# A change to a kernel

A Trainium2 kernel in raw Bass. Each change is traced through the code before it is run; then its result is given, and at the end why.

## The inputs

From the reference program:

~~~python
D_MODEL = 1024
BATCH = 1
SEQ = 512
DEPTH = 2
GRID_W = 64
CTX_LEN = 256
N_MIXERS = 2
N_A_LAYERS = (DEPTH + 1) // 2
N_B_LAYERS = DEPTH // 2
CHUNK = 64
EPS = 1e-6
N_MOD = 6
A_HEADS = 8
A_DK = D_MODEL // 16
A_DV = D_MODEL // 8
A_PROJ = 2 * A_HEADS * A_DK + 2 * A_HEADS * A_DV + 4 * A_HEADS
CONV_W = 5
B_HEADS = 8
B_DK = D_MODEL // B_HEADS
B_DV = D_MODEL // B_HEADS
B_PROJ = 2 * B_HEADS * B_DK + 2 * B_HEADS * B_DV
ROPE_BASE = 10000.0
N_EXPERTS = 16
EXPERT_FF = D_MODEL
CAPACITY_FACTOR = 2
DEPTH_2 = 1
MIX_WIDTH = D_MODEL
DA_HEADS = 4
DA_QK_DIM = 64
DA_V_DIM = 2 * DA_QK_DIM
DA_WIDTH = DA_HEADS * DA_V_DIM
GLA_HEADS = 4
GLA_V_DIM = 64
GLA_K_DIM = GLA_V_DIM // 2
GLA_WIDTH = GLA_HEADS * GLA_V_DIM
GLA_GATE_RANK = 16
GLA_GATE_NORM = 16.0
GLA_CHUNK = 64
POOL_WINDOWS = (2, 4, 8, 16)
POOL_GROUPS = 4
POOL_WIDTH = MIX_WIDTH - DA_WIDTH - GLA_WIDTH
POOL_GROUP_DIM = POOL_WIDTH // POOL_GROUPS
DA_Q_COLS = DA_HEADS * 2 * DA_QK_DIM
DA_V_COLS = DA_WIDTH
def setup_inputs(seed=0):
    out = dict(first_inputs(seed))
    for name, value in second_inputs(seed + 1).items():
        if name != "x":
            out[name + "_2"] = value
    return out
def setup_inputs(seed=0):
    import zlib
    import numpy as np
    out = dict(_drawn_inputs(seed))
    spreads = {}
    factors = {'norm_mix_g': 4.553,
     'norm_ffn_g': 4.888,
     'mlstm_conv_b': 8.0,
     'mlstm_igate_b': 8.0,
     'mlstm_head_norm_g': 5.833,
     'ret_group_norm_g': 8.0,
     'lambda_vecs_2': 5.166,
     'gla_gate_b_2': 5.596}
    for name, (base, spread) in spreads.items():
        noise = np.random.default_rng([zlib.crc32(name.encode()), seed]).standard_normal(out[name].shape)
        drawn = base * np.exp(spread * noise) if base else spread * noise
        out[name] = jnp.asarray(drawn.astype(out[name].dtype))
    for name, factor in factors.items():
        out[name] = (out[name] * factor).astype(out[name].dtype)
    return out
~~~

## The kernel

This version passes the check below. Parts that the changes do not touch are left out, as marked.

~~~python
from contextlib import ExitStack
import numpy as np
import concourse.bass as bass
from concourse import mybir
F32 = mybir.dt.float32
U32 = mybir.dt.uint32
ACT = mybir.ActivationFunctionType
ALU = mybir.AluOpType
AX_X = mybir.AxisListType.X
P = 128
D = 1024
KT = D // P
LAT, CTX = 512, 256
TOK = LAT + CTX
LT, CT = LAT // P, CTX // P
TT = LT + CT
# ... lines 17 to 20 left out
A_DK, DV = 64, 128
CONV_W = 5
EXPERTS = 16
CAP_LAT, CAP_CTX = 2 * LAT // EXPERTS, 2 * CTX // EXPERTS
GROUP = 32
CHUNK_COLS = 256
# ... lines 27 to 44 left out
BOTH = ((0, LAT), (LAT, TOK))
LATENT = ((0, LAT),)
class Signals:
    AT_ONCE = 70
    over = []
    def __init__(self, nc, stage):
        self.nc, self.stage, self.by_name = nc, stage, {}
    def __getitem__(self, name):
        if name not in self.by_name:
            self.by_name[name] = self.nc.alloc_semaphore(f"{self.stage}_{name}")
        return self.by_name[name]
    def release(self):
        Signals.over.extend(self.by_name.values())
        if len(Signals.over) >= Signals.AT_ONCE:
            Signals.clear(self.nc)
    @staticmethod
    def clear(nc):
        nc.clear_and_free_semaphores(list(Signals.over))
        Signals.over.clear()
        nc.all_engine_barrier()
def keep_awake(pe, K, bank, n):
    for _ in range(n):
        pe.matmul(bank[:, 0:P], K.ident[:], K.ones[:], start=True, stop=True, skip_group_check=True)
class Steps:
    def __init__(self, eng, sem, at=0):
        self.eng, self.sem, self.at = eng, sem, at
    def __call__(self, ins):
        self.at += 1
        ins.then_inc(self.sem, 1)
        self.eng.wait_ge(self.sem, self.at)
# ... lines 75 to 79 left out
        self.sumsq = sb("sumsq", [P, TOK])
# ... lines 81 to 83 left out
        self.gain = sb("gain", [P, DEPTH, 2, 2, KT, 1])
        self.cond = sb("cond", [P, KT, 32])
        self.ident = sb("ident", [P, P])
        self.ones = sb("ones", [P, P])
        self.router = sb("router", [P, DEPTH, KT, EXPERTS])
        self.router_landed = nc.alloc_semaphore("router_landed")
    def col(self, name, n=0):
        return self.vec[:, VEC_AT[name] + n, :]
    def cols(self, name, n):
        at = VEC_AT[name]
        return self.vec[:, at:at + n, 0]
def square_sums(ctx, nc, K, name, parts, ready, sq=None, pairs=False, open_end=False):
    if sq is None:
        sq = ctx.enter_context(nc.sbuf_tensor(f"{name}_sq", [P, 2, TOK], F32))
    def squares(act, sig, c=None):
        if open_end:
            which = [u for u in (2 * c - 2, 2 * c - 1) if u >= 0]
        elif pairs:
            which = [u for u in ((2 * c - 2, 2 * c - 1) if c < len(parts) // 2 - 1 else range(2 * c - 2, 2 * c + 2)) if u >= 0]
        else:
            which = range(len(parts))
        for u in which:
            k, a, b = parts[u]
            ready(act, sig, u)
            if u >= 2:
                act.wait_ge(sig["sq_summed"], u - 1)
            act.activation(sq[:, u % 2, a:b], K.x[:, k, a:b], ACT.Square).then_inc(sig["sq_squared"], 1)
    def sums(pool, sig):
        step = Steps(pool, sig["sq_summed"])
        for u, (k, a, b) in enumerate(parts):
            pool.wait_ge(sig["sq_squared"], u + 1)
            if k == 0:
                step(pool.tensor_copy(K.sumsq[:, a:b], sq[:, u % 2, a:b]))
            else:
                step(pool.tensor_tensor(K.sumsq[:, a:b], K.sumsq[:, a:b], sq[:, u % 2, a:b], ALU.add))
    return squares, sums
class Feed:
    SLOTS = 4
    def __init__(self, nc, ctx, name, layers, slots=None):
        self.layers = layers
        self.first = [0]
        for w, _, _ in layers:
            self.first.append(self.first[-1] + w.shape[0])
        words = max(kt * cols for _, kt, cols in layers)
        self.slots = slots
        if slots is None:
            self.slots = ctx.enter_context(nc.sbuf_tensor(f"{name}_slots", [P, self.SLOTS, words], F32))
        self.sig = Signals(nc, name)
        self.landed = [self.sig[f"landed_{s}"] for s in range(self.SLOTS)]
        self.at = 0
        self.asked = 0
    def place(self, g):
        layer = max(n for n in range(len(self.layers)) if self.first[n] <= g)
# ... lines 137 to 139 left out
    def slot(self, c, layer=None):
        layer = self.at if layer is None else layer
        _, kt, cols = self.layers[layer]
        return self.slots[:, (self.first[layer] + c) % self.SLOTS, 0:kt * cols].rearrange("p (k n) -> p k n", k=kt)
    def fill(self, sp, free, limit=None, layer=None):
        at = self.at if layer is None else layer
# ... lines 146 to 152 left out
    def wait(self, eng, c, layer=None):
        g = self.first[self.at if layer is None else layer] + c
        eng.wait_ge(self.landed[g % self.SLOTS], 16 * (g // self.SLOTS + 1))
    def done(self):
        self.at += 1
    def release(self):
        self.sig.release()
class Modulations:
    def __init__(self, nc, ctx, K, dram, sig, name, parts):
        sb = lambda n, s: ctx.enter_context(nc.sbuf_tensor(f"{name}_{n}", s, F32))
        pb = lambda n, s: ctx.enter_context(nc.psum_tensor(f"{name}_{n}", s, F32))
        self.K, self.dram, self.sig, self.parts = K, dram, sig, parts
        self.w = sb("ada_w", [P, KT, D])
        self.row = sb("ada_row", [P, D // 4])
        self.ps, self.ps_t = pb("ada_ps", [P, 512]), pb("ada_pst", [P, 512])
    def products(self, pe, n, landed):
        sig = self.sig
# ... lines 170 to 183 left out
    def finish(self, dve, n):
        sig, K = self.sig, self.K
        layer, part = self.parts[n]
        dve.wait_ge(sig["ada_turned"], n + 1)
        turned = self.ps_t[:, 0:2 * P].rearrange("p (b c r) -> p c b r", b=2, c=4)
        at = VEC_AT["ada_b"] + layer * 48 + part * KT
        bias = K.vec[:, at:at + KT, 0].rearrange("p (c b) -> p c b", b=2)
# ... lines 191 to 202 left out
class SideModulations(Modulations):
    PIECES = 4
    def __init__(self, nc, ctx, K, dram, sig, name, parts, room=None, rooms=None):
        sb = lambda n, s: ctx.enter_context(nc.sbuf_tensor(f"{name}_{n}", s, F32))
        self.K, self.dram, self.sig, self.parts = K, dram, sig, parts
        self.rooms = rooms or [(sb("ada_w", [P, 2, D])[:] if room is None else room).rearrange("p q (c n) -> p q c n", c=4)]
        self.row = sb("ada_row", [P, D // 4])
        self.bank = bank = ctx.enter_context(nc.psum_tensor(f"{name}_ada_ps", [P, 512], F32))
        self.ps, self.ps_t = bank[:, 0:256], bank[:, 256:512]
    def load(self, eng, m):
# ... lines 213 to 215 left out
        layer, part = self.parts[m // self.PIECES]
# ... lines 217 to 220 left out
        sig = self.sig
# ... lines 222 to 232 left out
    def turn(self, pe, n):
# ... lines 234 to 240 left out
class LateShift:
    CUTS = ((0, 4), (4, 6), (6, 8))
    def __init__(self, nc, K, dram, sixth, last):
        self.K, self.dram, self.sig, self.rooms = K, dram, Signals(nc, "late"), (sixth, last)
    def tile(self, k):
        return self.rooms[0][:, k] if k < 6 else self.rooms[1][:, k - 6]
    def load(self, eng):
# ... lines 248 to 253 left out
        sig = self.sig
# ... lines 255 to 268 left out
    def finish(self, dve):
        K = self.K
        dve.wait_ge(self.sig["turned"], 1)
        turned = self.ps_t.rearrange("p (b c r) -> p c b r", b=2, c=4)
        bias = K.cols("ada_b", KT).rearrange("p (c b) -> p c b", b=2)
        for r in range(2):
            ins = dve.tensor_tensor(K.mod[:, 0, r, 0:KT, 0].rearrange("p (c b) -> p c b", b=2), turned[:, :, :, r], bias, ALU.add)
        ins.then_inc(self.sig["made"], 1)
def first_stage(nc, K, dram, prefetch):
    sig = Signals(nc, "first")
    with ExitStack() as ctx:
# ... lines 280 to 282 left out
        root = K.total[:, 0:TT, 0]
        halves = ((0, KT // 2), (KT // 2, KT))
        with nc.Block() as block:
# ... lines 286 to 296 left out
            def _(act):
# ... lines 298 to 302 left out
                for k in range(KT):
                    if k % 4 == 0:
                        act.wait_ge(sig[f"x_{k // 4}"], 16)
                    act.activation(K.h[:, k], K.x[:, k], ACT.Square).then_inc(sig["squared"], 1)
                act.wait_ge(sig["summed"], 1)
                act.activation(K.sumsq[:], ps_q[:, 0:TOK], ACT.Copy).then_inc(sig["kept"], 1)
                act.wait_ge(sig["columns"], 1)
                act.activation(root, ps_c[:, 0:TT], ACT.Sqrt, bias=K.col("eps"), scale=1.0 / (32 * D)).then_inc(sig["root"], 1)
            @block.gpsimd
            def _(pool):
                pool.memset(K.ones[:], 1.0).then_inc(sig["ones"], 1)
            @block.tensor
            def _(pe):
                pe.wait_ge(sig["ones"], 1)
# ... lines 317 to 328 left out
                pe.wait_ge(sig["ident"], 16)
                mods.products(pe, 0, lambda k: pe.wait_ge(sig[f"w_{k // 4}"], 16) if k % 4 == 0 else None)
            @block.vector
            def _(dve):
                dve.memset(K.cond[:], 0.0).then_inc(sig["cleared"], 1)
                dve.wait_ge(sig["vec"], 16)
                dve.wait_ge(sig["root"], 1)
                dve.reciprocal(root, root)
                mods.evacuate(dve, 0)
    sig.release()
class Seven:
    FIRST, LATER, SPREAD = (1, 2, 5, 6, 7, 3, 4), (1, 6, 5, 7, 2, 3, 4), (1, 5, 2, 6, 7, 3, 4)
# ... lines 341 to 347 stand in the diff
        if prev:
            prev.next = self
            ps = prev.ps
        self.nc, self.K, self.feed, self.rhs, self.sums, self.evacuate = nc, K, feed, rhs, sums, evacuate
        self.make, self.by_token, self.mods, self.on_scalar = make, by_token, mods, on_scalar
        self.after, self.beside, self.limit, self.norm, self.awake, self.late = after, beside or {}, limit, norm, awake, late
        self.pair = by_token or cols == P
        self.half, self.hk = rhs.shape[2] // 2, kt // 2
        self.width = cols if self.pair else cols // 2
        self.groups = feed.layers[self.layer][0].shape[0] // (2 if self.pair else 1)
        self.per = self.half // P if by_token else 1
        self.items = [(g, t) for g in range(self.groups) for t in range(self.per)]
        self.N = self.width if by_token else self.half
        self.sig = Signals(nc, name)
        piece_at = ((1, 5, 9, 13), (21, 25, 29, 33)) if by_token else ((1, 3, 5, 8), (15, 17, 19, 22))
        self.piece_after = {divmod(at, 7): 4 * n + p for n in range(len(mods)) for p, at in enumerate(piece_at[n])}
        self.turned_in = {(3 * n + 2 if by_token else 2 * n + 1): n for n in range(len(mods))}
        self.lead = lead
# ... lines 366 to 375 stand in the diff
        self.side = SideModulations(nc, ctx, K, dram, self.sig, name, mods) if mods else None
        self.apart = isinstance(norm, Norm) and norm.given
        if norm:
            norm.begin(nc, ctx, self.sig, name, self.ps[:, 3:5].rearrange("p b n -> p (b n)"), self.ps[:, 5])
            if isinstance(norm, Norm) and norm.late:
                norm.late.borrow(self.side.row, self.side.bank)
        if late:
            late.begin(nc, ctx, self.sig, name)
    def order(self, c):
        if c == 0 and self.prev:
            return self.first_order or self.LATER
        if c in {c for c, _ in self.lead} or c == 0 and self.late:
            return self.SPREAD
        return self.FIRST if c == 0 else self.LATER
    def made(self, c, p):
        return self.issued.index((c, p)) + 1
    def done(self, c):
        return max(self.made(c, p) for p in range(1, 8))
# ... lines 394 to 400 stand in the diff
            return self.feed.slot(2 * g + i, self.layer)[:, rows, 0:self.width]
        return self.feed.slot(g, self.layer)[:, rows, i * self.width:(i + 1) * self.width]
    def bank(self, c, n):
        return self.ps[:, 6 if n == 3 else 3 * ((c + self.shift) % 2) + n, 0:self.N]
    def passed(self, eng, name, c):
        if c >= 0:
            eng.wait_ge(self.sig[name], c + 1)
        elif self.prev:
            eng.wait_ge(self.prev.sig[name], len(self.prev.items) + c + 1)
    def passed_u(self, eng, c, n):
        if c >= 0:
            eng.wait_ge(self.sig["u"], 2 * c + n)
        elif self.prev:
            eng.wait_ge(self.prev.sig["u"], 2 * (len(self.prev.items) + c) + n)
    def used(self, eng, g):
        if g >= 0:
            eng.wait_ge(self.sig["product"], self.done(self.per * (g + 1) - 1))
        elif self.prev:
            eng.wait_ge(self.prev.sig["product"], self.prev.done(self.prev.per * (self.prev.groups + g + 1) - 1))
    def second(self, c):
        return self.ps[:, 5, 0:self.N] if self.apart and c == 0 else self.bank(c, 0)
    def arrived(self, eng, g):
        for c in ((2 * g, 2 * g + 1) if self.pair else (g,)):
            self.feed.wait(eng, c, self.layer)
    def sync(self, sp):
        sig, feed, beside, limit = self.sig, self.feed, self.beside, self.limit
# ... lines 427 to 431 left out
        for c, (g, t) in enumerate(self.items):
            if "sync_with" in beside:
                beside["sync_with"](sp, c, lambda: sp.wait_ge(sig["product"], self.done(c - 1)))
# ... lines 435 to 438 left out
            if t == self.per - 1 and feed.asked < (limit or feed.first[-1]):
                sp.wait_ge(sig["product"], self.done(c))
# ... lines 441 to 443 left out
    def gpsimd(self, pool):
        if "gpsimd" in self.beside:
            self.beside["gpsimd"](pool, self.sig)
    def product(self, pe, c, p):
        sig, make, apart, K = self.sig, self.make, self.apart, self.K
        T1, T2, T3, T4 = self.sums
        g, t = self.items[c]
        A, B = self.A, self.B
        s1, s2, s4 = self.sums_of(g)
        b, w, x, begin = {1: (0, A(g, 0, 0), B(0, 0), True), 6: (3, s2, T2, True), 5: (1, s1, T1, True),
# ... lines 454 to 496 left out
        at = self.order(c).index(p)
        if (c, at) in self.piece_after:
# ... lines 499 to 503 left out
    def tensor(self, pe):
        if "tensor" in self.beside:
            self.beside["tensor"](pe, self.sig)
        awake_first, awake_end = self.awake
        if self.norm:
            self.norm.tensor(pe)
            keep_awake(pe, self.K, self.ps[:, 6], awake_first)
        for c, p in self.issued[len(self.lead):]:
            self.product(pe, c, p)
        if awake_end:
            pe.wait_ge(self.sig["u"], 2 * len(self.items) - 1)
            keep_awake(pe, self.K, self.ps[:, 6], awake_end)
    def scalar(self, act):
        sig, apart = self.sig, self.apart
# ... lines 518 to 540 left out
        sig, A = self.sig, self.A
# ... lines 542 to 550 left out
    def first_sum(self, dve):
        dve.tensor_tensor(self.sums[0], self.B(0, 1), self.B(0, 0), ALU.subtract).then_inc(self.sig["t"], 1)
    def vector(self, dve):
        sig, B, norm, per = self.sig, self.B, self.norm, self.per
        T1, T2, T3, T4 = self.sums
        first, fifth, U, V = self.first, self.fifth, self.U, self.V
        bank, made = self.bank, self.made
        step = Steps(dve, sig["dve"])
# ... lines 559 to 566 left out
        if self.late:
            self.late.wait(dve, KT - 1)
        if self.make:
# ... lines 570 to 572 left out
            dve.tensor_tensor(T2, B(1, 1), T1, ALU.subtract).then_inc(sig["t"], 1)
            dve.tensor_tensor(T3, B(1, 1), B(0, 1), ALU.subtract).then_inc(sig["t"], 1)
            dve.wait_ge(sig["t"], 2)
            dve.tensor_tensor(T4, B(1, 0), T2, ALU.subtract).then_inc(sig["t"], 1)
        if "vector" in self.beside:
            self.beside["vector"](dve, sig)
        for c, (g, t) in enumerate(self.items):
# ... lines 580 to 585 left out
            dve.wait_ge(sig["product"], made(c, 6))
            dve.wait_ge(sig["kept"], 2 * c + 1)
            self.passed(dve, "c21", c - 1)
            dve.tensor_tensor(U, bank(c, 3), first, ALU.add).then_inc(sig["u"], 1)
            dve.wait_ge(sig["kept"], 2 * c + 2)
            dve.wait_ge(sig["u"], 2 * c + 1)
            self.passed(dve, "c22", c - 1)
            dve.tensor_tensor(V, U, fifth, ALU.add).then_inc(sig["u"], 1)
            dve.wait_ge(sig["u"], 2 * c + 2)
            dve.wait_ge(sig["product"], made(c, 7))
            put(1, 1, bank(c, 2), V).then_inc(sig["c22"], 1)
            if self.late and c == 0:
                self.late.vector(dve)
            if c in self.turned_in:
                self.side.keep_row(dve, self.turned_in[c])
            if t == 0 and g + 1 < self.groups:
# ... lines 602 to 607 stand in the diff
            dve.wait_ge(sig["product"], made(c, 3))
            put(0, 1, bank(c, 1), U).then_inc(sig["c12"], 1)
            if c in self.turned_in:
                self.side.finish(dve, self.turned_in[c])
            dve.wait_ge(sig["product"], made(c, 4))
            put(1, 0, bank(c, 2), U).then_inc(sig["c21"], 1)
            if self.after:
                self.after(dve, sig, c)
    def release(self):
        self.feed.done()
        self.sig.release()
def in_turn(nc, *stages):
# ... lines 620 to 640 left out
    for S in stages:
        S.release()
def seven(nc, K, dram, name, feed, rhs, sums, evacuate, **how):
    with ExitStack() as ctx:
        in_turn(nc, Seven(nc, ctx, K, dram, name, feed, rhs, sums, evacuate, **how))
def four_sums(*rooms):
    out = []
    for room, n, half in rooms:
# ... lines 649 to 651 left out
def tails(K):
    return [t[:, k:k + 4, LAT:TOK] for t in (K.x, K.h) for k in (0, 4)]
def silu_behind(out, width):
    def first(act, n, a, b, psum):
        return act.activation(out[:, n, a:b], psum, ACT.Silu)
    def others(act, sig, c):
        act.wait_ge(sig["c12"], c + 1)
        act.activation(out[:, 2 * c, width // 2:width], out[:, 2 * c, width // 2:width], ACT.Silu)
        act.wait_ge(sig["c21"], c + 1)
        act.activation(out[:, 2 * c + 1, 0:width], out[:, 2 * c + 1, 0:width], ACT.Silu)
    return first, others
def add_into(out):
    return lambda dve, step, n, a, b, psum, extra: plus(dve, out[:, n, a:b], psum, extra)
# ... lines 665 to 668 left out
class Norm:
    def __init__(self, K, segments, gain, shift, given=False, late=None):
        self.K, self.segments, self.gain, self.shift, self.given, self.late = K, segments, gain, shift, given, late
        self.tiles = segments[-1][1] // P
    def begin(self, nc, ctx, sig, name, ps, columns):
        self.sig, self.ps, self.columns = sig, ps, columns
        sb = lambda n, s: ctx.enter_context(nc.sbuf_tensor(f"{name}_{n}", s, F32))
        self.root = sb("norm_root", [P, TT])
        self.diag = self.K.sumsq[:].rearrange("p (t i) -> p t i", i=P)
    def wait(self, eng, k):
        eng.wait_ge(self.sig["normed"], k + 1)
    def tensor(self, pe):
        K, sig = self.K, self.sig
        if not self.given:
            for t in range(self.tiles):
                mm = pe.matmul(self.columns[:, t:t + 1], K.sumsq[:, t * P:(t + 1) * P], K.ones[:, 0:1], start=True, stop=True)
            mm.then_inc(sig["norm_summed"], 1)
        pe.wait_ge(sig["norm_diag"], 1)
        for a, b in self.segments:
            mm = pe.matmul(self.ps[:, a:b], K.ones[:], self.K.sumsq[:, a:b], start=True, stop=True)
        mm.then_inc(sig["norm_spread"], 1)
        if self.late:
            self.late.tensor(pe)
    def scalar(self, act, meanwhile=None):
        K, sig = self.K, self.sig
        if not self.given:
            act.wait_ge(sig["norm_summed"], 1)
            act.activation(self.root[:, 0:self.tiles], self.columns[:, 0:self.tiles], ACT.Sqrt, bias=K.col("eps"),
                           scale=1.0 / D).then_inc(sig["norm_root"], 1)
# ... lines 698 to 708 left out
        K, sig, n = self.K, self.sig, self.tiles
# ... lines 710 to 727 left out
class DoubleNorm:
    def __init__(self, K, once):
        self.K, self.once = K, once
    def begin(self, nc, ctx, sig, name, ps, columns):
        self.sig, self.ps = sig, ps
        sb = lambda n, s: ctx.enter_context(nc.sbuf_tensor(f"{name}_{n}", s, F32))
        self.mean, self.s, self.gains = sb("norm_mean", [P, LT]), sb("norm_s", [P, LT]), sb("norm_gains", [P, KT, 1])
        self.diag = sb("norm_diag", [P, 2, LT, P])
    def wait(self, eng, k):
        eng.wait_ge(self.sig["normed"], k + 1)
    def tensor(self, pe):
        for n in range(2):
            pe.wait_ge(self.sig["norm_diag"], n + 1)
            pe.matmul(self.ps[:, n * LAT:(n + 1) * LAT], self.K.ones[:], self.diag[:, n].rearrange("p t i -> p (t i)"),
                      start=True, stop=True).then_inc(self.sig["norm_spread"], 1)
    def scalar(self, act):
        K, sig = self.K, self.sig
        act.wait_ge(sig["norm_mean"], 1)
        act.activation(self.s[:], self.mean[:], ACT.Sqrt, bias=K.col("eps"), scale=1.0 / D).then_inc(sig["norm_root"], 1)
        act.wait_ge(sig["norm_spread"], 2)
        act.activation(self.once[:], self.ps[:, LAT:2 * LAT], ACT.Copy).then_inc(sig["once"], 1)
    def vector(self, dve):
        K, sig = self.K, self.sig
        step = Steps(dve, sig["norm_dve"])
        r = K.total[:, 0:LT, 0]
        spread = lambda col: (K.ident[:].unsqueeze(1).to_broadcast([P, LT, P]), col.unsqueeze(2).to_broadcast([P, LT, P]))
        step(dve.tensor_tensor(self.mean[:], K.total[:, 0:LT, 1], r, ALU.mult))
        dve.tensor_tensor(self.mean[:], self.mean[:], r, ALU.mult).then_inc(sig["norm_mean"], 1)
        step(dve.tensor_tensor(self.gains[:, :, 0], K.cols("final_g", KT), K.cols("attn_norm_g", KT), ALU.mult))
        dve.wait_ge(sig["norm_root"], 1)
        step(dve.reciprocal(self.s[:], self.s[:]))
        step(dve.tensor_tensor(self.s[:], self.s[:], r, ALU.mult))
        dve.tensor_tensor(self.diag[:, 0], *spread(self.s[:]), ALU.mult).then_inc(sig["norm_diag"], 1)
        dve.tensor_tensor(self.diag[:, 1], *spread(r), ALU.mult).then_inc(sig["norm_diag"], 1)
        dve.wait_ge(sig["norm_spread"], 1)
        for k in range(KT):
# ... lines 764 to 769 stand in the diff
def sums_beside(ctx, nc, K, name, width, upto=KT):
    squares, sums = square_sums(ctx, nc, K, name, [(k, 0, width) for k in range(upto)],
                                lambda eng, sig, u: eng.wait_ge(sig["c12" if u % 2 == 0 else "c21"], u // 2 + 1), pairs=True,
                                open_end=upto < KT)
    return {"scalar": squares, "gpsimd": sums}
def add_gated(K, layer, part):
    def evacuate(dve, step, n, a, b, psum, extra):
        cuts = [a] + [LAT] * (a < LAT < b) + [b]
        for a0, b0 in zip(cuts, cuts[1:]):
            gate = K.mod[:, layer, int(a0 >= LAT), (3 * part + 2) * KT + n, :]
            xv = K.x[:, n, a0:b0]
            if extra is not None:
# ... lines 782 to 791 left out
def log_sigmoid_on_scalar(act, sig, key, y):
    act.wait_ge(sig[key + "_abs"], 1)
    act.activation(y, y, ACT.Exp, scale=-1.0).then_inc(sig[key + "_exp"], 1)
    act.wait_ge(sig[key + "_exp"], 1)
    act.activation(y, y, ACT.Ln, bias=1.0).then_inc(sig[key + "_log"], 1)
COPIES = 4
GATE, UP, DOWN = 0, 1, 2
def route(nc, K, dram, layer, nt, streams, sorting, sorting_landed, ids, shift_rows, xs, xs_made, next_gather,
          prefetch, prefetch_into_h):
    name = f"route{layer}"
    T = nt * P
    sig = Signals(nc, name)
    router = K.router[:, layer]
    with ExitStack() as ctx:
# ... lines 806 to 811 left out
        scaled = even[:, 0:len(streams) * KT * EXPERTS].rearrange("p (r k e) -> p r k e", k=KT, e=EXPERTS)
        offset = sb("offset", [EXPERTS, 2])
        aff = sb("aff", [P, nt, EXPERTS])
        root, top, total = sb("root", [P, nt]), sb("top", [P, nt]), sb("total", [P, nt])
        R = 2 * EXPERTS * COPIES
        G = nt // 2
        blocks = (slice(0, COPIES), slice(COPIES // 2, COPIES))
        at = len(streams) * KT * EXPERTS
# ... lines 820 to 827 left out
        at = (2 * LT + nt - LT) * GROUP
# ... lines 829 to 847 left out
        with nc.Block(no_gpsimd_drain=True) as block:
# ... lines 849 to 855 left out
            def _(pe):
# ... lines 857 to 879 left out
                def turn_h(u):
                    tt, half = units[u]
# ... lines 882 to 895 left out
                for r in range(len(streams)):
                    for k in range(KT):
                        q, half = k // 2, k % 2
# ... lines 899 to 925 left out
            def _(act):
                def gain(k):
                    for r, (t0, t1, _, _) in enumerate(streams):
                        ins = act.activation(K.h[:, k, t0 * P:t1 * P], K.x[:, k, t0 * P:t1 * P], ACT.Copy,
                                             scale=K.gain[:, layer, 1, r, k, :])
                    ins.then_inc(sig["gained"], 1)
# ... lines 932 to 1038 left out
                    dve.tensor_scalar(ids["rows"][:, groups], turned[0][:, groups], 4.0, K.col("quarter", r), ALU.mult,
                                      ALU.add).then_inc(sig["ids"], 1)
# ... lines 1041 to 1053 left out
    parts, at = [], 0
# ... lines 1055 to 1058 left out
class Experts:
    BESIDE = (((), (0, 1, 2), (3, 4, 11), (5, 6, 12)), ((0, 1, 2, 3, 4, 5, 6, 19), (10,), (11,), (12,)))
    def __init__(self, nc, K, dram, layer, room, slots):
        self.layer, self.room, self.SLOTS, self.dram = layer, room, slots, dram
        self.sig = Signals(nc, f"moe{layer}")
# ... lines 1064 to 1071 left out
        self.late = (slots - 1,) if layer == 1 else ()
# ... lines 1073 to 1075 left out
        order = [(0, GATE)]
# ... lines 1077 to 1086 left out
        at = self.slot(n)
        return self.homes[at] if at < self.SLOTS else self.guests[at - self.SLOTS]
    def wait(self, pe, n):
        slot, loads = self.landing[n]
        pe.wait_ge(self.landed[slot], 16 * loads)
    def load(self, sp, n, count=1):
        source, at = self.source[n], self.slot(n)
# ... lines 1094 to 1119 left out
        early = [n for part in self.BESIDE[self.layer] for n in part]
# ... lines 1121 to 1126 left out
def experts_stage(nc, K, dram, layer, segments, W):
# ... lines 1128 to 1130 left out
    G = ns // GROUP
# ... lines 1132 to 1134 left out
    QUARTER = D // 4
# ... lines 1136 to 1138 left out
    with ExitStack() as ctx:
# ... lines 1140 to 1145 left out
        sig = W.sig
        sorting = sb("sorting", [P, 2 + 3 * EXPERTS])
        rows = K.sumsq[:].rearrange("p (g n) -> p g n", g=G) if both else sb("rows", [P, G, QUARTER])[:]
# ... lines 1149 to 1158 left out
        with ExitStack() as sub:
            sbs = lambda n, s: sub.enter_context(nc.sbuf_tensor(f"{name}_{n}", s, F32))
# ... lines 1161 to 1465 left out
                        dve.tensor_tensor(weigh[:, :, 1], K.cols("final_g", KT), K.cols("final_g", KT),
                                          ALU.mult).then_inc(sig["weigh"], 1)
# ... lines 1468 to 1530 left out
    rows = slice(32 * d, 32 * d + HEADS)
# ... lines 1532 to 1568 left out
        for n, u, rows in ((0, 0, gate_rows[:, 0]), (0, 1, gate_rows[:, 2]), (1, 0, weights[:, 1])):
# ... lines 1570 to 1586 left out
        for kind, (t, bias) in enumerate(((ig, "ig_b"), (fg, "fg_b"))):
# ... lines 1588 to 1614 left out
        dve.sem_inc(sig["rows"], 1)
# ... lines 1616 to 1637 left out
def mlstm_values(nc, K, dram, feed, qk, v, o, gate_rows, gate_tok, gate_w, gate_w_landed, chunks, o_slots):
    _, kt, cols = feed.layers[feed.at]
    pairs = feed.chunks() * TT // 2
    BUFFERS = 3
    sig = Signals(nc, "v")
# ... lines 1643 to 1652 left out
        product = lambda u: ps[:, u % BUFFERS].rearrange("p (m n) -> p m n", m=2)
# ... lines 1654 to 1730 left out
def convolve(K, qk, conv, dve, sig, c, before=0):
# ... lines 1732 to 1755 left out
    sig = chunks["sig"]
# ... lines 1757 to 1768 left out
    sig, E = chunks["sig"], chunks["E"]
    act.wait_ge(sig["masked"], h + 1)
    for t in tiles:
        at = slice(t * P, (t + 1) * P)
# ... lines 1773 to 1776 left out
    sig, W = chunks["sig"], chunks["W"]
# ... lines 1778 to 1782 left out
    sig, E, W, decay = (chunks[n] for n in ("sig", "E", "W", "decay"))
# ... lines 1784 to 1800 left out
        half = lambda h: slice(A_DK * (h % 2), A_DK * (h % 2 + 1))
# ... lines 1802 to 1940 left out
                def first(h, q):
                    n = unit(h, q)
                    act.wait_ge(sig["r"], n + 1)
                    for b in range(2):
                        ins = act.activation(y[h][:, 2 * q + b], out(n)[:, b, 0, 0:DV], ACT.Copy, scale=r[:, n % 2, b, 0:1])
                    ins.then_inc(sig["first"], 1)
                def squares(h, tiles):
                    act.wait_ge(sig["normed"], unit(h, 3))
                    for t in tiles:
                        if h:
                            act.wait_ge(sig["squared"], TT * (h - 1) + t + 1)
                        act.activation(K.sumsq[:, tile(t)], y[h][:, t], ACT.Square, accum_out=ss[:, h, t:t + 1]
                                       ).then_inc(sig["squared"], 1)
# ... lines 1954 to 2102 left out
def mlstm_layer(nc, K, dram, W):
    with ExitStack() as ctx:
        sb = lambda n, s: ctx.enter_context(nc.sbuf_tensor(n, s, F32))
        gate_room, qk_room, v, o, slots = words_of(W.room, *MLSTM_ROOMS)
# ... lines 2107 to 2113 left out
        feed = Feed(nc, ctx, "feed_m", [(dram[n], KT, CHUNK_COLS) for n in ("mlstm_qk", "mlstm_v", "mlstm_w_out")],
                    slots.rearrange("p (s n) -> p s n", s=Feed.SLOTS))
# ... lines 2116 to 2118 left out
        with ExitStack() as sub:
            sbs = lambda n, s: sub.enter_context(nc.sbuf_tensor(f"mlstm_{n}", s, F32))
# ... lines 2121 to 2134 left out
        late = LateShift(nc, K, dram, v_flat[:, 0:6 * D].rearrange("p (k n) -> p k n", k=6),
                         gate_flat[:, 0:2 * D].rearrange("p (k n) -> p k n", k=2))
# ... lines 2137 to 2163 left out
            def silu(act, sig, c):
                if c >= 1:
                    act.wait_ge(sig["conv"], PER_PAIR * c)
                    conv_silu(K, qk, act, c - 1)
# ... lines 2168 to 2172 left out
    def __init__(self, nc, ctx, dram):
        sb = lambda n, s: ctx.enter_context(nc.sbuf_tensor(f"rope_{n}", s, F32))
        self.dram = dram
        self.cos, self.sin, self.swapped = sb("cos", [P, LAT]), sb("sin", [P, LAT]), sb("swapped", [P, 2, 4, LAT])
# ... lines 2177 to 2186 left out
        step = Steps(dve, sig["rope"], 3 * u)
        wide = lambda t: t[:].unsqueeze(1).to_broadcast([P, 4, LAT])
# ... lines 2189 to 2214 left out
RETENTION_ROOMS = (HEADS * LAT, TT * D, HEADS * LAT, HEADS * TOK, Feed.SLOTS * KT * CHUNK_COLS)
def retention_layer(nc, K, dram, W):
    SCALE = DV ** -0.5
    NT = 5 * P + 4
    with ExitStack() as ctx:
        sb = lambda n, s: ctx.enter_context(nc.sbuf_tensor(f"ret_{n}", s, F32))
        q, v, g, k, slots = words_of(W.room, *RETENTION_ROOMS)
        feed = Feed(nc, ctx, "feed_r", [(dram[n], KT, CHUNK_COLS) for n in ("ret_k", "ret_v", "ret_q", "ret_g", "ret_w_out")],
                    slots.rearrange("p (s n) -> p s n", s=Feed.SLOTS))
# ... lines 2224 to 2307 left out
        with ExitStack() as sub:
            sbs = lambda n, s: sub.enter_context(nc.sbuf_tensor(f"reta_{n}", s, F32))
# ... lines 2310 to 2322 left out
            FIRST, LAST = LT, LT + 1
# ... lines 2324 to 2568 left out
def hybrid_tables(nc, ctx, dram, mixed):
    sb = lambda n, s: ctx.enter_context(nc.sbuf_tensor(f"hyt_{n}", s, F32))
    NB = 5 * P
    T = {"w_lr": sb("w_lr", [P, KT, 32]), "gla_gate_w": sb("gate_w", [P, P]), "keep": sb("keep", [P, LAT]),
# ... lines 2573 to 2590 left out
def hybrid_mixers(nc, K, dram, feed, f, v, mixed, T, sig):
    H, C, PAD = DA_HEADS, GLA_CHUNK, 16
    N, W, NB = LAT // C, GLA_HEADS * GLA_DV, 5 * P
    units = [(h, i) for h in range(H) for i in (range(LT) if h < H - 1 else reversed(range(LT)))]
    NUM = len(units)
    with ExitStack() as ctx:
# ... lines 2597 to 2618 left out
        with nc.Block() as block:
# ... lines 2620 to 2843 left out
            def _(act):
# ... lines 2845 to 2953 left out
                for part, (a, e) in enumerate(((P, LAT), (0, P))):
                    act.wait_ge(sig["last_summed"], part + 1)
                    act.activation(last_root[group(H - 1), a:e], ps[group(H - 1), (3, 5)[part], a:e], ACT.Ln,
                                   bias=K.col("eps")[group(H - 1)]).then_inc(sig["last_log"], 1)
                    act.wait_ge(sig["last_log"], part + 1)
                    act.activation(last_root[group(H - 1), a:e], last_root[group(H - 1), a:e], ACT.Exp,
                                   scale=-0.5).then_inc(sig["last_root"], 1)
# ... lines 2961 to 3085 left out
            def _(pool):
# ... lines 3087 to 3100 left out
                for g in range(4):
                    rows = slice(64 * (g % 2), 64 * (g % 2) + 64)
                    sums = (ub, ua)[g % 2]
                    step(pool.tensor_tensor(halves(sums[rows, g // 2, PAD:]), halves(sums[rows, g // 2, PAD:]),
                                            share[rows, 2 * (g // 2):2 * (g // 2) + 2], ALU.mult))
                    step(pool.tensor_tensor(ub[rows, g // 2, PAD:], sums[rows, g // 2, PAD:], f[rows, 12 + g // 2], ALU.subtract))
                pool.sem_inc(sig["pooled"], 1)
        feed.done()
def hybrid_block(nc, K, dram, out):
    def add(dve, step, n, a, b, psum, extra):
        xv = K.x[:, n, a:b]
        if extra is not None:
# ... lines 3113 to 3145 stand in the diff
            step(dve.tensor_tensor(whole, psum, extra, ALU.add))
            return dve.tensor_tensor(fv, whole, fv, ALU.mult)
        def store(act, sig, c):
            last = KT // 2 - 1
            for done in [c - 1] * (c > 0) + [c] * (c == last):
                for i, quad in enumerate(("c12", "c21")):
                    act.wait_ge(sig[quad], done + 1)
# ... lines 3153 to 3163 stand in the diff
            if c == HF // 2:
                for quad in ("c11", "c12", "c21", "c22"):
                    dve.wait_ge(sig[quad], c + 1)
                ffd.first_sum(dve)
# ... lines 3168 to 3180 stand in the diff
        K = Kept(nc, ctx)
        with nc.sbuf_tensor("room0", [P, sum(MLSTM_ROOMS)], F32) as room:
            W = Experts(nc, K, dram, 0, room[:], 14)
            mlstm_layer(nc, K, dram, W)
            experts_stage(nc, K, dram, 0, BOTH, W)
        with nc.sbuf_tensor("room1", [P, sum(RETENTION_ROOMS)], F32) as room:
            W = Experts(nc, K, dram, 1, room[:], 16)
            retention_layer(nc, K, dram, W)
            experts_stage(nc, K, dram, 1, LATENT, W)
        hybrid_block(nc, K, dram, out)
        Signals.clear(nc)
def constants():
# ... lines 3193 to 3215 left out
    wide = np.zeros((P, P), f)
# ... lines 3217 to 3254 left out
def lay_out(i):
# ... lines 3256 to 3282 left out
    for layer in range(DEPTH):
# ... lines 3284 to 3289 left out
        if layer == 1:
            last = w[EXPERTS * 3 - 1].reshape(2, 4, P, 2, D // 2).transpose(3, 0, 2, 1, 4).reshape(4, P, 2, D)
# ... lines 3292 to 3334 left out
~~~

## The check

Each version is built for the chip and then run in the instruction-level simulator with its race detector on. The run must end, and the outputs must be finite and agree with the reference within bounds. A version can fail by a data race, a semaphore race, a deadlock, NaN or inf, wrong values, a read of memory that it has not written, or a refusal by the build. The simulator fills memory that was never written with NaN and refuses most reads of bytes that still belong to an earlier tile.

## Change 1, to the kernel above

~~~diff
--- before.py
+++ after.py
@@ -341,7 +341,7 @@
     def __init__(self, nc, ctx, K, dram, name, feed, rhs, sums, evacuate, make=True, by_token=False, mods=(), on_scalar=None,
                  after=None, beside=None, limit=None, norm=None, awake=(0, 0), late=None, rooms=None, ps=None, lead=(),
                  prev=None, turn=0, ready=None, order=None):
-        self.layer = feed.at if prev is None else prev.layer + 1
+        self.layer = prev.layer + 1 if prev and prev.feed is feed else feed.at
         _, kt, cols = feed.layers[self.layer]
         self.prev, self.next, self.turn, self.ready, self.first_order = prev, None, turn, ready, order
         self.shift = (prev.shift + len(prev.items)) % 2 if prev else 0
@@ -366,10 +366,13 @@
         self.issued = list(lead) + [(c, p) for c in range(len(self.items)) for p in self.order(c) if (c, p) not in lead]
         if rooms:
             S, keep = rooms
-            self.S = S.rearrange("p (b n k w) -> p b n k w", b=2, n=3, k=self.hk)
+            if not isinstance(S, tuple):
+                S = S[:, 0:S.shape[1] // 2], S[:, S.shape[1] // 2:]
+            self.S = [t.rearrange("p (n k w) -> p n k w", n=3, k=self.hk) for t in S]
             keep = keep.rearrange("p (n t) -> p n t", n=4)[:, :, 0:self.N]
         else:
-            self.S = ctx.enter_context(nc.sbuf_tensor(f"{name}_s", [P, 2, 3, self.hk, self.width], F32))[:]
+            S = ctx.enter_context(nc.sbuf_tensor(f"{name}_s", [P, 2, 3, self.hk, self.width], F32))
+            self.S = [S[:, half] for half in range(2)]
             keep = ctx.enter_context(nc.sbuf_tensor(f"{name}_keep", [P, 4, self.N], F32))[:]
         self.first, self.fifth, self.U, self.V = (keep[:, n] for n in range(4))
         self.ps = ps if ps is not None else ctx.enter_context(nc.psum_tensor(f"{name}_ps", [P, 7, 512], F32))
@@ -394,7 +397,7 @@
     def B(self, j, i):
         return self.rhs[:, j * self.hk:(j + 1) * self.hk, i * self.half:(i + 1) * self.half]
     def sums_of(self, g):
-        return [self.S[:, (g + self.turn) % 2, n] for n in range(3)]
+        return [self.S[(g + self.turn) % 2][:, n] for n in range(3)]
     def A(self, g, i, j):
         rows = slice(j * self.hk, (j + 1) * self.hk)
         if self.pair:
@@ -602,6 +605,9 @@
                 self.weight_sums(dve, g + 1)
             elif c == len(self.items) - 1 and self.next:
                 self.next.weight_sums(dve, 0)
+                if self.next.late:
+                    self.next.late.wait(dve, self.next.hk - 1)
+                    self.next.first_sum(dve)
             if not self.on_scalar:
                 dve.wait_ge(sig["product"], made(c, 2))
                 put(0, 0, self.second(c), first if self.apart and c == 0 else None).then_inc(sig["c11"], 1)
@@ -764,6 +770,93 @@
             dve.scalar_tensor_tensor(K.h[:, k, 0:LAT], K.x[:, k, 0:LAT], self.gains[:, k, :], self.ps[:, 0:LAT],
                                      ALU.mult, ALU.mult).then_inc(sig["normed"], 1)
         dve.wait_ge(sig["once"], 1)
+class LateNorm:
+    SUMMED = KT - 2
+    def __init__(self, K, gain, scale, root, diag, sq, ready):
+        self.K, self.gain, self.scale, self.root, self.diag, self.sq, self.ready = K, gain, scale, root, diag, sq, ready
+    def begin(self, nc, ctx, sig, name):
+        self.sig = sig
+        self.bank = ctx.enter_context(nc.psum_tensor(f"{name}_norm_ps", [P, 512], F32))
+    def wait(self, eng, k):
+        eng.wait_ge(self.sig["gained"], k + 1)
+    def times_gain(self, act, k):
+        act.activation(self.K.h[:, k, 0:LAT], self.K.x[:, k, 0:LAT], ACT.Copy, scale=self.gain(k)).then_inc(self.sig["gained"], 1)
+    def tensor(self, pe, c, p):
+        K, sig = self.K, self.sig
+        if (c, p) == (0, 6):
+            pe.wait_ge(sig["late_summed"], 2)
+            for t in range(LT):
+                mm = pe.matmul(self.bank[:, t:t + 1], K.sumsq[:, t * P:(t + 1) * P], K.ones[:, 0:1], start=True, stop=True)
+            mm.then_inc(sig["late_columns"], 1)
+        if (c, p) == (0, 4):
+            pe.wait_ge(sig["late_diag"], 1)
+            pe.matmul(self.bank[:], K.ones[:], self.diag, start=True, stop=True).then_inc(sig["late_spread"], 1)
+    def scalar_begin(self, act):
+        for k in range(self.SUMMED, KT):
+            self.ready(act, k)
+            self.times_gain(act, k)
+    def scalar_squares(self, act):
+        for n, k in enumerate(range(self.SUMMED, KT)):
+            act.activation(self.sq[:, n], self.K.x[:, k, 0:LAT], ACT.Square).then_inc(self.sig["late_squared"], 1)
+    def sums(self, pool):
+        K, sig = self.K, self.sig
+        step = Steps(pool, sig["late_summed"])
+        for n in range(KT - self.SUMMED):
+            pool.wait_ge(sig["late_squared"], n + 1)
+            step(pool.tensor_tensor(K.sumsq[:, 0:LAT], K.sumsq[:, 0:LAT], self.sq[:, n], ALU.add))
+    def scalar_root(self, act):
+        act.wait_ge(self.sig["late_columns"], 1)
+        act.activation(self.root, self.bank[:, 0:LT], ACT.Sqrt, bias=self.K.col("eps"),
+                       scale=1.0 / D).then_inc(self.sig["late_root"], 1)
+    def vector(self, dve):
+        K, sig = self.K, self.sig
+        dve.wait_ge(sig["late_root"], 1)
+        dve.reciprocal(self.root, self.root).then_inc(sig["late_inverse"], 1)
+        dve.wait_ge(sig["late_inverse"], 1)
+        dve.tensor_tensor(self.diag.rearrange("p (t i) -> p t i", i=P), K.ident[:].unsqueeze(1).to_broadcast([P, LT, P]),
+                          self.root.unsqueeze(2).to_broadcast([P, LT, P]), ALU.mult).then_inc(sig["late_diag"], 1)
+    def scalar_scale(self, act):
+        act.wait_ge(self.sig["late_spread"], 1)
+        act.activation(self.scale, self.bank[:], ACT.Copy).then_inc(self.sig["late_scale"], 1)
+class ScaledGate:
+    def __init__(self, nc, ff, late, last):
+        self.ff, self.late, self.last = ff, late, last
+        self.sig = Signals(nc, "gate")
+    def rows(self, c):
+        return self.ff[:, 2 * c:2 * c + 2, :]
+    def times_scale(self, pool, c):
+        wide = self.late.scale.unsqueeze(1).to_broadcast([P, 2, LAT])
+        return pool.tensor_tensor(self.rows(c), self.rows(c), wide, ALU.mult)
+    def silu(self, act, c):
+        act.wait_ge(self.sig["scaled"], c + 1)
+        act.activation(self.rows(c), self.rows(c), ACT.Silu).then_inc(self.sig["silu"], 1)
+    def begin(self, pool, sig, c):
+        for quad in ("c11", "c22", "c12", "c21"):
+            pool.wait_ge(sig[quad], c + 1)
+        self.times_scale(pool, c).then_inc(self.sig["scaled"], 1)
+    def finish(self, pool, c):
+        pool.wait_ge(self.sig["silu"], c + 1)
+        self.times_scale(pool, c).then_inc(self.sig["gate"], 1)
+    def gpsimd(self, pool, sig):
+        self.late.sums(pool)
+        pool.wait_ge(sig["late_scale"], 1)
+        for c in range(self.last + 1):
+            self.begin(pool, sig, c)
+            if c >= 1:
+                self.finish(pool, c - 1)
+    def scalar(self, act, sig, c):
+        if c == 0:
+            self.late.scalar_scale(act)
+        else:
+            self.silu(act, c - 1)
+    def last_gpsimd(self, pool, sig):
+        self.finish(pool, self.last)
+    def last_scalar(self, act, sig, c):
+        if c == 0:
+            self.silu(act, self.last)
+    def wait(self, dve, n):
+        if n >= 2 * self.last:
+            dve.wait_ge(self.sig["gate"], self.last + 1)
 def modulated_norm(K, layer, part, segments, given=False, late=None):
     return Norm(K, segments, lambda r, k: K.gain[:, layer, part, r, k, :],
                 lambda r, k: K.mod[:, layer, r, 3 * part * KT + k, :], given, late)
@@ -3113,33 +3206,52 @@
             step(dve.tensor_tensor(xv, xv, extra, ALU.add))
         return dve.tensor_tensor(xv, xv, psum, ALU.add)
     latents = K.h[:, :, 0:LAT]
-    with ExitStack() as ctx:
-        feed = Feed(nc, ctx, "feed_h", [(dram[n], KT, CHUNK_COLS) for n in ("hy_in", "hy_v", "hy_w_out")])
-        once = ctx.enter_context(nc.sbuf_tensor("hy_once", [P, LAT], F32))
-        f = ctx.enter_context(nc.sbuf_tensor("hy_f", [P, 14, LAT], F32))
-        v = ctx.enter_context(nc.sbuf_tensor("hy_v", [P, LT, 768], F32))
-        mixed = ctx.enter_context(nc.sbuf_tensor("hy_mixed", [P, KT, LAT], F32))
-        sig = Signals(nc, "hym")
-        tables = hybrid_tables(nc, ctx, dram, mixed)
-        def finish_x(dve, sig, c):
-            for k in (c + 1,) if c else (0, 1):
-                dve.scalar_tensor_tensor(K.x[:, k, 0:LAT], K.x[:, k, 0:LAT], K.col("final_g", k), once[:], ALU.mult, ALU.mult)
-        seven(nc, K, dram, "hin", feed, latents, tails(K), add_into(f), after=finish_x, norm=DoubleNorm(K, once),
-              beside={"gpsimd": lambda pool, _: tables["load"](pool, sig)})
-        hybrid_mixers(nc, K, dram, feed, f, v, mixed, tables, sig)
-        sig.release()
-        seven(nc, K, dram, "hout", feed, mixed, tails(K), add, beside=sums_beside(ctx, nc, K, "hout", LAT), awake=(0, 16))
-        feed.release()
     FT = FFN // P
     HF = FT // 2
     with ExitStack() as ctx:
-        feed = Feed(nc, ctx, "feed_f", [(dram["ffn_gate"], KT, CHUNK_COLS), (dram["ffn_up"], KT, CHUNK_COLS),
-                                        (dram["ffn_down"], FT, P)])
+        feed = Feed(nc, ctx, "feed_h", [(dram[n], KT, CHUNK_COLS) for n in ("hy_in", "hy_v", "hy_w_out")])
         ff = ctx.enter_context(nc.sbuf_tensor("ff", [P, FT, LAT], F32))
+        f, mixed = ff[:, 0:14], ff[:, 14:14 + KT]
+        with ExitStack() as early:
+            once = early.enter_context(nc.sbuf_tensor("hy_once", [P, LAT], F32))
+            v = early.enter_context(nc.sbuf_tensor("hy_v", [P, LT, 768], F32))
+            sig = Signals(nc, "hym")
+            tables = hybrid_tables(nc, early, dram, mixed)
+            def finish_x(dve, sig, c):
+                for k in (c + 1,) if c else (0, 1):
+                    dve.scalar_tensor_tensor(K.x[:, k, 0:LAT], K.x[:, k, 0:LAT], K.col("final_g", k), once[:], ALU.mult, ALU.mult)
+            seven(nc, K, dram, "hin", feed, latents, tails(K), add_into(f), after=finish_x, norm=DoubleNorm(K, once),
+                  beside={"gpsimd": lambda pool, _: tables["load"](pool, sig)})
+            hybrid_mixers(nc, K, dram, feed, f, v, mixed, tables, sig)
+            sig.release()
+        feed_f = Feed(nc, ctx, "feed_f", [(dram["ffn_gate"], KT, CHUNK_COLS), (dram["ffn_up"], KT, CHUNK_COLS),
+                                          (dram["ffn_down"], FT, P)])
+        sums = 3 * HF * P
+        s = ctx.enter_context(nc.sbuf_tensor("ff_s", [P, sums], F32))[:]
+        keep = ctx.enter_context(nc.sbuf_tensor("ff_keep", [P, 4 * LAT // 2], F32))[:]
+        small = s[:, 0:2 * 3 * KT // 2 * P]
+        after_out = feed.slots[:].rearrange("p s n -> p (s n)")
+        T1 = after_out[:, 0:HF * LAT // 2].rearrange("p (k t) -> p k t", k=HF)
+        first_half = after_out[:, HF * LAT // 2:HF * LAT // 2 + sums]
         product = ctx.enter_context(nc.sbuf_tensor("ff_product", [P, 4, LAT // 2], F32))
-        first, others = silu_behind(ff, LAT)
+        gate_scale = ctx.enter_context(nc.sbuf_tensor("ff_scale", [P, LAT], F32))[:]
+        root = ctx.enter_context(nc.sbuf_tensor("ff_root", [P, LT], F32))[:]
+        def last_of_x(act, k):
+            act.wait_ge(hout.sig["c12" if k % 2 == 0 else "c21"], k // 2 + 1)
+        late = LateNorm(K, lambda k: K.col("ffn_norm_g", k), gate_scale, root, product[:, 2:4].rearrange("p n t -> p (n t)"),
+                        ff[:, FT - 2:FT], last_of_x)
+        gate = ScaledGate(nc, ff, late, HF - 1)
+        squares, add_squares = square_sums(ctx, nc, K, "hout", [(k, 0, LAT) for k in range(KT - 2)], lambda act, sig, u: last_of_x(act, u),
+                                           sq=ff[:, 10:12], open_end=True)
+        def squares_and_gains(act, sig, c):
+            squares(act, sig, c)
+            for k in (2 * c - 2, 2 * c - 1) if c else ():
+                late.times_gain(act, k)
+        def first(act, n, a, b, psum):
+            return act.activation(ff[:, n, a:b], psum, ACT.Copy)
         def multiply(dve, step, n, a, b, psum, extra):
             fv = ff[:, n, a:b]
+            gate.wait(dve, n)
             if extra is None:
                 return dve.tensor_tensor(fv, psum, fv, ALU.mult)
             whole = product[:, 2 * (n % 2) + (a > 0)]
@@ -3153,11 +3265,6 @@
                     act.dma_start(out[:, 2 * done + i], K.x[:, 2 * done + i, 0:LAT]).then_inc(sig["stored"], 16)
             if c == last:
                 act.wait_ge(sig["stored"], 16 * KT)
-        sums = 3 * HF * P
-        s = ctx.enter_context(nc.sbuf_tensor("ff_s", [P, 2 * sums], F32))[:]
-        keep = ctx.enter_context(nc.sbuf_tensor("ff_keep", [P, 4 * LAT // 2], F32))[:]
-        small = s[:, sums:sums + 2 * 3 * KT // 2 * P]
-        T1 = ctx.enter_context(nc.sbuf_tensor("ff_t1", [P, HF, LAT // 2], F32))
         room = K.h[:].rearrange("p k t -> p (k t)")
         T2, T4 = (room[:, n * HF * LAT // 2:(n + 1) * HF * LAT // 2].rearrange("p (k t) -> p k t", k=HF) for n in range(2))
         def begin_down(dve, sig, c):
@@ -3168,13 +3275,17 @@
         def all_made(eng, c, p):
             if c == 0 and p == 2:
                 eng.wait_ge(ffu.sig["c21"], HF)
-        ffg = Seven(nc, ctx, K, dram, "ffg", feed, latents, tails(K), add_into(ff), on_scalar=first, beside={"scalar": others},
-                    norm=Norm(K, LATENT, lambda r, k: K.col("ffn_norm_g", k), None), rooms=(small, keep))
-        ffu = Seven(nc, ctx, K, dram, "ffu", feed, latents, tails(K), multiply, make=False, after=begin_down,
-                    rooms=(small, keep), prev=ffg, turn=1)
-        ffd = Seven(nc, ctx, K, dram, "ffd", feed, ff, [T1[:], T2, ff[:, 0:HF, LAT // 2:LAT], T4], add, make="begun",
-                    beside={"scalar": store}, rooms=(s, keep), prev=ffu, ready=all_made, order=Seven.SPREAD)
-        in_turn(nc, ffg, ffu, ffd)
+        hout = Seven(nc, ctx, K, dram, "hout", feed, mixed, tails(K), add, rooms=(small, keep),
+                     beside={"scalar": squares_and_gains, "gpsimd": add_squares})
+        ffg = Seven(nc, ctx, K, dram, "ffg", feed_f, latents, tails(K), add_into(ff), make="begun", on_scalar=first, late=late,
+                    beside={"scalar": gate.scalar, "gpsimd": gate.gpsimd}, rooms=(small, keep), prev=hout, order=Seven.SPREAD)
+        ffu = Seven(nc, ctx, K, dram, "ffu", feed_f, latents, tails(K), multiply, make=False, after=begin_down,
+                    beside={"scalar": gate.last_scalar, "gpsimd": gate.last_gpsimd}, rooms=(small, keep), prev=ffg, turn=1)
+        ffd = Seven(nc, ctx, K, dram, "ffd", feed_f, ff, [T1, T2, ff[:, 0:HF, LAT // 2:LAT], T4], add, make="begun",
+                    beside={"scalar": store}, rooms=((first_half, s), keep), prev=ffu, ready=all_made, order=Seven.SPREAD)
+        in_turn(nc, hout, ffg, ffu, ffd)
+        gate.sig.release()
+        feed_f.release()
         feed.release()
 def program(nc, dram, out):
     with ExitStack() as ctx:
~~~

### Trace

1. Hunks in order.
- `self.layer` takes `prev.layer + 1` only for a shared feed.
- `self.S` becomes a list of two halves, and `sums_of` indexes it.
- `vector` gains, at a stage's last item, `next.late.wait` and `next.first_sum`.
- `LateNorm` is new: one PSUM bank, and semaphores gained, late_squared, late_summed, late_columns, late_root, late_inverse, late_diag, late_spread and late_scale.
- `ScaledGate` is new: semaphores scaled, silu and gate, on rows of `ff`.
- `hybrid_block`: `f` and `mixed` move into `ff`; `feed_h` stays alive beside `feed_f`; T1 and `first_half` lie over the `feed_h` slots; `hout` joins the chain hout, ffg, ffu, ffd; the norm of ffg is deferred.

2. Layers. `feed_h.at` is 2 after hin and the mixers, so hout takes `hy_w_out`. ffg has another feed, so it takes `feed_f.at` = 0; ffu takes 1 and ffd 2. These match the lists.

3. Weight-sum halves. `small` has 2·3·4·128 = 3072 words, each half 1536 = 3·4·128. hout groups 0..3 use halves 0,1,0,1. ffg group 0 takes half 0; `used(-2)` maps to hout group 4-2+1-1 = 2, the last user of that half. ffg group 10 takes half 0, and ffu with turn=1 starts on half 1. No clash appears.

4. Space. `f` has 14 rows and `mixed` 8, so FT is at least 22; take 22 and HF = 11. `feed_h` slots hold 4·2048 = 8192 words. T1 takes 2816 and `first_half` ends at 2816 + 4224 = 7040, which fits. Before, the ffn part was 45056 (ff) + 45056 (feed) + 4096 + 33792 + 4096 + 11264 + 24 (the root of ffg's norm) = 143384 bytes. Now it is 32768 + 45056 + 45056 + 16896 + 4096 + 4096 + 2048 + 16 = 150032. x and h are 49152, sumsq 3072, and cond, ident, ones and router 3072. That is 205328, against about 212992 usable per partition on the Trainium skill's SBUF page. The remaining kept tiles (mod 768, gain 256, vec) look small, though vec's length is left out. PSUM is 7 banks plus the late bank, 8 in all.

5. Do the squares in hout overwrite live data? They go to `ff[:, 10:12]`, part of dead `f`. Calls c=1,2,3 take u = 0,1 / 2,3 / 4,5, each behind c12 or c21 of item c-1. The gains follow in order, so `gained` reaches 4 in call c=2. DVE at hout item 3 waits for 4 (`hk - 1` = 3), which is already on its way.

6. Does ffg's `first_sum` overwrite hout's T1 too early? It comes after `wait_ge(sig["product"], made(c, 7))`. LATER is 1,6,5,7,2,3,4, so product 5, which reads T1, is already complete. T2 to T4 are rewritten in ffg's vector, after hout's DVE waited on made(3,4). That closes the T buffers.

7. `late.sq` is `ff[:, 20:22]`, which is `mixed` rows 6 and 7. `scalar_begin` waits hout c21 ≥ 4, and the DVE write behind it waited on product 4, the last of hout. So PE has finished with `mixed` before ACT writes, given that `scalar_begin` runs before `scalar_squares`; the calling lines are left out.

8. Norm chain. ACT squares x6 and x7, Pool adds with a wait each (late_summed 2), PE at (0,6) makes columns, ACT the root, DVE after c22 of item 0 makes the diagonal, and PE at (0,4) spreads it. SPREAD puts 6 and 7 before 4, so DVE can reach `late.vector` before PE blocks. The diagonal lies in `product[:, 2:4]`, first rewritten in ffu. The bank is reused only after late_root. The matmul is 512 fp32 columns, one bank. Mathematically G·s, then Silu, then ·s, then times unscaled U gives silu(sG)·sU, as needed.

9. Gate pipeline. Pool issues begin(0), begin(1), finish(0), begin(2), finish(1), ..., begin(10), finish(9), then in ffu finish(10). ACT issues silu(c-1) in ffg item c, and silu(10) in ffu item 0. No cycle: silu(k) needs scaled k+1, from begin(k), and finish(k) needs silu k+1.

10. Who orders Pool's `finish` writes before `multiply` in ffu, which reads and writes `ff[:, n]` on DVE? The wait is `if n >= 2 * self.last: dve.wait_ge(self.sig["gate"], self.last + 1)`, thus only n = 20 and 21. For smaller n the order must be indirect. silu(k) waits on begin(k), which Pool issues after finish(k-2); ACT then feeds DVE through `kept`. At best silu(9) carries finish(7), and silu(10), run in ffu item 0, carries finish(8). Hence rows 0 to 17 may be covered before items 0 to 8.

11. Item 9 touches n = 18 and 19. Their last Pool access is finish(9), the rewrite by the scale, issued after begin(10). The increment of begin(10) is `scaled` = 11, before finish(9), so silu(10) carries nothing about it. After finish(9) Pool increments only `gate` (10, then 11). The only printed wait on `gate` is the one for n ≥ 20, reached in item 10. DVE's waits in item 9 are on product, kept, u, the c-quads and, in `weight_sums`, s and the feed's landed semaphore, raised by PE, ACT, DVE and SP's DMAs. None passes through finish(9).

12. Could a stage boundary order it? `in_turn` is left out. The stages wait on their predecessors' semaphores (`passed`, `used` with `self.prev`), which points to engines running on without a barrier. `last_gpsimd` finishing row pair 10 in ffu shows Pool's work crossing the boundary with its own semaphore. `begin_down` at c = 5 waits only on ffu's quads.

13. Also the indirect cover for finish(0..8) uses Pool's in-order queue as completion. The Trainium skill's GPSIMD page says a Q7 core starts the next instruction as soon as its share is done, and an instruction completes when all eight cores are done; each core keeps its own partitions in order, so begin(k) complete implies its predecessor's shares are complete. That part holds; rows 18 and 19 still have nothing.

14. Weighing. In simulated time finish(9) is probably done long before item 9, so values would be right; the weakness is a missing order, certain on every schedule unless `in_turn` synchronises Pool. The initial fill of `feed_f` by a stage with `prev` is in left-out lines and stays open. The forecast is a data race on `ff[:, 18:20]` between Pool's finish(9) and DVE's multiply in ffu item 9.

Verdict before the run: it fails with a data race (chance of passing: 40 in 100).

### Result

The version failed with a data race.

~~~text
RaceCondition: Single-core race (core 0)
READ(ff) without proper synchronization with prior op WRITE(ff) which is Pool instruction #226, but this READ is only synchronized with Pool instructions through #225.
Prior Instruction I-19911 :  PL TensorTensor wait:S[gate_silu]>=10 out=[dt.float32@ff_set+9216:[[11264, 128], [1, 1024]]] in=[dt.float32@ff_set+9216:[[11264, 128], [1, 1024]], dt.float32@ff_scale_set:[[512, 128], [0, 2], [1, 512]]] op=AluOpType.mult  update:S[gate_gate]++1
Current Instruction I-22371 : DVE TensorTensor wait:S[ffu_dve]>=28 out=[dt.float32@ff_set+9984:[[11264, 128], [1, 256]]] in=[dt.float32@ff_product_set+768:[[1024, 128], [1, 256]], dt.float32@ff_set+9984:[[11264, 128], [1, 256]]] op=AluOpType.mult  update:S[ffu_c22]++1
~~~

## Trying a fix

Step 11 found it: Pool #226 is `finish(9)`, waiting `gate_silu` >= 10 at ff+9216, row 18; DVE's c22 read at ff+9984 is row 19's second half. Sync through #225 matches `begin(10)`. `ScaledGate.wait` must count each row pair's own `gate` increment.

~~~diff
--- before.py
+++ after.py
@@ -856,6 +856,5 @@
             self.silu(act, self.last)
     def wait(self, dve, n):
-        if n >= 2 * self.last:
-            dve.wait_ge(self.sig["gate"], self.last + 1)
+        dve.wait_ge(self.sig["gate"], n // 2 + 1)
 def modulated_norm(K, layer, part, segments, given=False, late=None):
     return Norm(K, segments, lambda r, k: K.gain[:, layer, part, r, k, :],
~~~

Row n belongs to pair n // 2, whose `finish` raises `gate` to n // 2 + 1, so rows 18 and 19 now wait for 10 and rows 20 and 21 still for 11. Later increments come from the same Pool sequence, after the counted ones. No wait closes a cycle: `finish(9)` needs only ffg work, `finish(10)` only ACT's item 0. The remaining risk is a fault in item 10 or ffd that the stop hid. Chance of passing: 87 in 100.

The patched version passed the check.

The run confirms that waiting for each pair's `gate` count closes the race and that nothing failed behind it; the patched version was not run on a chip. The patch cures the fault and gives up no part of the change. "must count each row pair's own `gate` increment" is too wide: the uncovered pair was rows 18 and 19. For rows 0 to 17 the waits make explicit the order of the detour in step 10, which rests on left-out lines.

## Why change 1 failed

The deciding rule comes from the code and the message: a semaphore raised by one Pool instruction says nothing about a later one. Before the change no such order was needed: Silu ran on ACT through `silu_behind`, and Pool did not touch `ff` in these stages.

The Trainium skill's page "Trainium Architecture — The Big Picture" calls unsynchronised concurrent access to the same memory a real hazard. Here items 0 to 8 of `ffu` come before the read, but no wait makes `finish(9)` end before it.

The trace in hindsight. The forecast was right. Step 11 decided it, with the detour of step 10 and the in-order argument of step 13; the message's split between Pool instructions bears them out.

Step 11's list of DVE's waits in item 9 leaves out `ffu_dve`, which the message shows; DVE raises it itself, so the conclusion stands. Step 4's list of remaining kept tiles leaves out `K.total`, whose allocation is not printed.

Step 12 rested on the left-out `in_turn`; the message settles that no boundary ordered this pair. Step 4's 768 bytes for `mod`, and step 7's call order in `scalar`, rest on left-out lines. The doubt about filling `feed_f` produced no failure in the patched version, which leaves `Feed` alone.

To carry over. When a consumer's wait on a producer's semaphore is limited to the last items, find for each skipped item the increment that covers it, and check the item just below the threshold: in a software pipeline the detour through the next stage may stop one instruction short.
